# Compressed attention branch: four heads packed in 32-row strips for one transpose, with per-head value products in the shared output bank

A Trainium2 kernel in Tile, reviewed for correctness before it was run.

## The reference

~~~python
import math
import numpy as np
import jax
import jax.numpy as jnp
from jax import lax
D_MODEL = 1024
BATCH = 1
SEQ = 512
DEPTH = 2
N_A_LAYERS = DEPTH // 2
N_B_LAYERS = DEPTH - N_A_LAYERS
DN_ALPHA = (2.0 * DEPTH) ** 0.25
DN_BETA = (8.0 * DEPTH) ** -0.25
LN_EPS = 1e-5
FFN_DIM = int(math.ceil(8 * D_MODEL / 3 / 256)) * 256
SGU_HIDDEN = 4 * D_MODEL
SGU_HALF = SGU_HIDDEN // 2
SGU_GROUPS = 8
SGU_GROUP_DIM = SGU_HALF // SGU_GROUPS
SGU_CHUNK = 128
N_HEADS = 16
N_KV_GROUPS = 4
HEADS_PER_GROUP = N_HEADS // N_KV_GROUPS
HEAD_DIM = D_MODEL // N_HEADS
CMP_LEN = 32
CMP_STRIDE = 16
PHI_HIDDEN = 256
SEL_LEN = 64
SEL_TOP_N = 8
N_LOCAL_BLOCKS = 2
WINDOW = 512
NSA_Q_BLOCK = 32
N_KV_SLOTS = 6
REL_BUCKETS = 32
REL_MAX_DIST = 128
NEG = -1e30
kernel_name = 'yoco_gmlp_nsa_macaron_deepnorm'
def layer_norm(x, g, b):
    xf = x.astype(jnp.float32)
    mu = jnp.mean(xf, axis=-1, keepdims=True)
    var = jnp.mean(jnp.square(xf - mu), axis=-1, keepdims=True)
    y = (xf - mu) * lax.rsqrt(var + LN_EPS)
    return (y * g.astype(jnp.float32) + b.astype(jnp.float32)).astype(x.dtype)
def post_norm(x, sub, g, b):
    return layer_norm(DN_ALPHA * x + sub, g, b)
def swiglu(x, w1, w3, w2):
    return (jax.nn.silu(x @ w1) * (x @ w3)) @ w2
def rel_bucket(dist):
    n = jnp.maximum(dist, 0)
    max_exact = REL_BUCKETS // 2
    nf = jnp.maximum(n, 1).astype(jnp.float32)
    large = max_exact + (jnp.log(nf / max_exact) / math.log(REL_MAX_DIST / max_exact)
                         * (REL_BUCKETS - max_exact)).astype(jnp.int32)
    return jnp.where(n < max_exact, n, jnp.minimum(large, REL_BUCKETS - 1))
def chunked_sgu_mixer(x, w_in, ln_g, ln_b, w_s, b_s, w_out):
    B, S, _ = x.shape
    z = jax.nn.gelu(x @ w_in, approximate=False)
    u, v = jnp.split(z, 2, axis=-1)
    v = layer_norm(v, ln_g, ln_b)
    n_chunks = S // SGU_CHUNK
    v = v.reshape(B, n_chunks, SGU_CHUNK, SGU_GROUPS, SGU_GROUP_DIM)
    causal = jnp.tril(jnp.ones((SGU_CHUNK, SGU_CHUNK), dtype=bool))
    w = jnp.where(causal[None], w_s, jnp.zeros_like(w_s))
    mixed = jnp.einsum('gts,bnsgc->bntgc', w, v) + b_s.T[None, None, :, :, None]
    return (u * mixed.reshape(B, S, SGU_HALF)) @ w_out
def compress(kv, pe, w1, b1, w2):
    B, S, G, Dh = kv.shape
    n_sub = CMP_LEN // CMP_STRIDE
    n_chunks = S // CMP_STRIDE
    n_cmp = n_chunks - n_sub + 1
    chunks = kv.reshape(B, n_chunks, CMP_STRIDE, G, Dh)
    blocks = jnp.concatenate([chunks[:, i:i + n_cmp] for i in range(n_sub)], axis=2)
    blocks = blocks + pe[None, None, :, None, :]
    flat = blocks.transpose(0, 1, 3, 2, 4).reshape(B, n_cmp, G, CMP_LEN * Dh)
    return jax.nn.gelu(flat @ w1 + b1, approximate=False) @ w2
def nsa_shared_kv(h, kv_w, cmp_pe, cmp_w1, cmp_b1, cmp_w2):
    B, S, _ = h.shape
    kv = (h @ kv_w).reshape(B, S, N_KV_SLOTS, N_KV_GROUPS, HEAD_DIM)
    k_cmp = compress(kv[:, :, 0], cmp_pe[0], cmp_w1[0], cmp_b1[0], cmp_w2[0])
    v_cmp = compress(kv[:, :, 1], cmp_pe[1], cmp_w1[1], cmp_b1[1], cmp_w2[1])
    n_sel = S // SEL_LEN
    k_sel = kv[:, :, 2].reshape(B, n_sel, SEL_LEN, N_KV_GROUPS, HEAD_DIM).transpose(0, 3, 1, 2, 4)
    v_sel = kv[:, :, 3].reshape(B, n_sel, SEL_LEN, N_KV_GROUPS, HEAD_DIM).transpose(0, 3, 1, 2, 4)
    pad = ((0, 0), (WINDOW, 0), (0, 0), (0, 0))
    k_win = jnp.pad(kv[:, :, 4], pad)
    v_win = jnp.pad(kv[:, :, 5], pad)
    return (k_cmp, v_cmp, k_sel, v_sel, k_win, v_win)
def masked_softmax(s, mask):
    p = jax.nn.softmax(jnp.where(mask, s, NEG), axis=-1)
    return jnp.where(mask, p, 0.0)
def cmp_to_sel_overlap(n_cmp, n_sel):
    i = np.arange(n_cmp)[:, None]
    j = np.arange(n_sel)[None, :]
    ov = (i * CMP_STRIDE < (j + 1) * SEL_LEN) & (i * CMP_STRIDE + CMP_LEN > j * SEL_LEN)
    return ov.astype(np.float32)
def nsa_mixer(h, shared, w_qg, w_o, rel_table):
    k_cmp, v_cmp, k_sel, v_sel, k_win, v_win = shared
    B, S, _ = h.shape
    G, HG, Dh, QB = N_KV_GROUPS, HEADS_PER_GROUP, HEAD_DIM, NSA_Q_BLOCK
    qg = h @ w_qg
    q = qg[..., :N_HEADS * Dh].reshape(B, S, G, HG, Dh) * (Dh ** -0.5)
    gates = jax.nn.sigmoid(qg[..., N_HEADS * Dh:]).reshape(B, S, G, HG, 3)
    n_qb = S // QB
    n_cmp = k_cmp.shape[1]
    n_sel = k_sel.shape[2]
    n_top = min(SEL_TOP_N, n_sel)
    overlap = jnp.asarray(cmp_to_sel_overlap(n_cmp, n_sel))
    cmp_end = jnp.arange(n_cmp, dtype=jnp.int32) * CMP_STRIDE + (CMP_LEN - 1)
    sel_ids = jnp.arange(n_sel, dtype=jnp.int32)
    b_idx = jnp.arange(B)[:, None, None]
    g_idx = jnp.arange(G)[None, :, None]
    g_idx4 = jnp.arange(G)[None, :, None, None]
    tbl_g = rel_table.reshape(REL_BUCKETS, G, HG)
    def head_bias(dist):
        return rel_table[rel_bucket(dist)].reshape(dist.shape + (G, HG)).transpose(2, 3, 0, 1).astype(jnp.float32)
    def block(args):
        q_b, g_b, q0 = args
        t = q0 + jnp.arange(QB, dtype=jnp.int32)
        dist_c = t[:, None] - cmp_end[None, :]
        mask_c = dist_c >= 0
        s_c = jnp.einsum('bqghd,bngd->bghqn', q_b, k_cmp).astype(jnp.float32) + head_bias(dist_c)
        p_c = masked_softmax(s_c, mask_c)
        o_c = jnp.einsum('bghqn,bngd->bqghd', p_c.astype(v_cmp.dtype), v_cmp)
        imp = jnp.einsum('bghqn,nj->bgqj', p_c, overlap)
        cur = t // SEL_LEN
        valid = sel_ids[None, :] <= cur[:, None]
        forced = valid & ((sel_ids[None, :] == 0) | (sel_ids[None, :] > cur[:, None] - N_LOCAL_BLOCKS))
        imp = jnp.where(forced, -NEG, jnp.where(valid, imp, NEG))
        _, idx = lax.top_k(imp, n_top)
        flat = idx.reshape(B, G, QB * n_top)
        k_g = k_sel[b_idx, g_idx, flat].reshape(B, G, QB, n_top * SEL_LEN, Dh)
        v_g = v_sel[b_idx, g_idx, flat].reshape(B, G, QB, n_top * SEL_LEN, Dh)
        pos = (idx[..., None] * SEL_LEN + jnp.arange(SEL_LEN, dtype=jnp.int32)).reshape(B, G, QB, n_top * SEL_LEN)
        dist_s = t[None, None, :, None] - pos
        mask_s = (dist_s >= 0)[:, :, None]
        bias_s = tbl_g[rel_bucket(dist_s), g_idx4].transpose(0, 1, 4, 2, 3).astype(jnp.float32)
        s_s = jnp.einsum('bqghd,bgqkd->bghqk', q_b, k_g).astype(jnp.float32) + bias_s
        p_s = masked_softmax(s_s, mask_s)
        o_s = jnp.einsum('bghqk,bgqkd->bqghd', p_s.astype(v_g.dtype), v_g)
        k_w = lax.dynamic_slice_in_dim(k_win, q0, WINDOW + QB, axis=1)
        v_w = lax.dynamic_slice_in_dim(v_win, q0, WINDOW + QB, axis=1)
        pos_w = q0 - WINDOW + jnp.arange(WINDOW + QB, dtype=jnp.int32)
        dist_w = t[:, None] - pos_w[None, :]
        mask_w = (dist_w >= 0) & (dist_w < WINDOW) & (pos_w[None, :] >= 0)
        s_w = jnp.einsum('bqghd,bkgd->bghqk', q_b, k_w).astype(jnp.float32) + head_bias(dist_w)
        p_w = masked_softmax(s_w, mask_w)
        o_w = jnp.einsum('bghqk,bkgd->bqghd', p_w.astype(v_w.dtype), v_w)
        return g_b[..., 0:1] * o_c + g_b[..., 1:2] * o_s + g_b[..., 2:3] * o_w
    q_blocks = q.reshape(B, n_qb, QB, G, HG, Dh).swapaxes(0, 1)
    g_blocks = gates.reshape(B, n_qb, QB, G, HG, 3).swapaxes(0, 1)
    starts = jnp.arange(n_qb, dtype=jnp.int32) * QB
    out = lax.map(block, (q_blocks, g_blocks, starts))
    out = out.swapaxes(0, 1).reshape(B, S, N_HEADS * Dh)
    return out @ w_o
def setup_inputs(seed: int = 0) -> dict:
    key = jax.random.key(seed)
    ks = jax.random.split(key, 24)
    f32 = jnp.float32
    def nrm(k, shape, scale):
        return jax.random.normal(k, shape, f32) * scale
    kv_scale = jnp.array([1.0, DN_BETA, 1.0, DN_BETA, 1.0, DN_BETA], f32)[None, :, None]
    kv_w = (nrm(ks[13], (D_MODEL, N_KV_SLOTS, N_KV_GROUPS * HEAD_DIM), D_MODEL ** -0.5) * kv_scale)
    return {
        'x': nrm(ks[0], (BATCH, SEQ, D_MODEL), 1.0),
        'rel_table': nrm(ks[1], (REL_BUCKETS, N_HEADS), 0.5),
        'ln_g': 1.0 + nrm(ks[2], (DEPTH, 3, D_MODEL), 0.05),
        'ln_b': nrm(ks[3], (DEPTH, 3, D_MODEL), 0.02),
        'ffn_w1': nrm(ks[4], (DEPTH, 2, D_MODEL, FFN_DIM), D_MODEL ** -0.5),
        'ffn_w3': nrm(ks[5], (DEPTH, 2, D_MODEL, FFN_DIM), D_MODEL ** -0.5),
        'ffn_w2': nrm(ks[6], (DEPTH, 2, FFN_DIM, D_MODEL), DN_BETA * FFN_DIM ** -0.5),
        'sgu_w_in': nrm(ks[7], (N_A_LAYERS, D_MODEL, SGU_HIDDEN), D_MODEL ** -0.5),
        'sgu_ln_g': 1.0 + nrm(ks[8], (N_A_LAYERS, SGU_HALF), 0.05),
        'sgu_ln_b': nrm(ks[9], (N_A_LAYERS, SGU_HALF), 0.02),
        'sgu_w_s': nrm(ks[10], (N_A_LAYERS, SGU_GROUPS, SGU_CHUNK, SGU_CHUNK), 0.05),
        'sgu_b_s': 1.0 + nrm(ks[11], (N_A_LAYERS, SGU_GROUPS, SGU_CHUNK), 0.05),
        'sgu_w_out': nrm(ks[12], (N_A_LAYERS, SGU_HALF, D_MODEL), DN_BETA * SGU_HALF ** -0.5),
        'kv_w': kv_w.reshape(D_MODEL, N_KV_SLOTS * N_KV_GROUPS * HEAD_DIM),
        'cmp_pe': nrm(ks[14], (2, CMP_LEN, HEAD_DIM), 0.5),
        'cmp_w1': nrm(ks[15], (2, CMP_LEN * HEAD_DIM, PHI_HIDDEN), (CMP_LEN * HEAD_DIM) ** -0.5),
        'cmp_b1': nrm(ks[16], (2, PHI_HIDDEN), 0.02),
        'cmp_w2': nrm(ks[17], (2, PHI_HIDDEN, HEAD_DIM), PHI_HIDDEN ** -0.5),
        'nsa_w_qg': nrm(ks[18], (N_B_LAYERS, D_MODEL, N_HEADS * HEAD_DIM + 3 * N_HEADS), D_MODEL ** -0.5),
        'nsa_w_o': nrm(ks[19], (N_B_LAYERS, N_HEADS * HEAD_DIM, D_MODEL), DN_BETA * (N_HEADS * HEAD_DIM) ** -0.5),
    }
def reference(x, rel_table, ln_g, ln_b, ffn_w1, ffn_w3, ffn_w2, sgu_w_in, sgu_ln_g, sgu_ln_b, sgu_w_s,
              sgu_b_s, sgu_w_out, kv_w, cmp_pe, cmp_w1, cmp_b1, cmp_w2, nsa_w_qg, nsa_w_o):
    h = x
    shared = None
    for layer in range(DEPTH):
        if layer == N_A_LAYERS:
            shared = nsa_shared_kv(h, kv_w, cmp_pe, cmp_w1, cmp_b1, cmp_w2)
        h = post_norm(h, 0.5 * swiglu(h, ffn_w1[layer, 0], ffn_w3[layer, 0], ffn_w2[layer, 0]),
                      ln_g[layer, 0], ln_b[layer, 0])
        if layer < N_A_LAYERS:
            a = layer
            mix = chunked_sgu_mixer(h, sgu_w_in[a], sgu_ln_g[a], sgu_ln_b[a], sgu_w_s[a], sgu_b_s[a], sgu_w_out[a])
        else:
            bl = layer - N_A_LAYERS
            mix = nsa_mixer(h, shared, nsa_w_qg[bl], nsa_w_o[bl], rel_table)
        h = post_norm(h, mix, ln_g[layer, 1], ln_b[layer, 1])
        h = post_norm(h, 0.5 * swiglu(h, ffn_w1[layer, 1], ffn_w3[layer, 1], ffn_w2[layer, 1]),
                      ln_g[layer, 2], ln_b[layer, 2])
    return h
_drawn_inputs = setup_inputs
def setup_inputs(seed=0):
    import zlib
    import numpy as np
    out = dict(_drawn_inputs(seed))
    spreads = {}
    factors = {'rel_table': 4.711,
     'sgu_ln_g': 21.43,
     'sgu_ln_b': 51.509,
     'sgu_b_s': 5.0,
     'cmp_b1': 24.036}
    for name, (base, spread) in spreads.items():
        noise = np.random.default_rng([zlib.crc32(name.encode()), seed]).standard_normal(out[name].shape)
        drawn = base * np.exp(spread * noise) if base else spread * noise
        out[name] = jnp.asarray(drawn.astype(out[name].dtype))
    for name, factor in factors.items():
        out[name] = (out[name] * factor).astype(out[name].dtype)
    return out
~~~

## The kernel before

This version passed the check below.

Parts that the change does not touch are left out, as marked.

~~~python
import itertools
import math
from contextlib import ExitStack
import concourse.bass as bass
import concourse.tile as tile
from concourse import mybir
from concourse.masks import make_identity
from concourse._compat import with_exitstack
F32 = mybir.dt.float32
F32R = mybir.dt.float32r
AF = mybir.ActivationFunctionType
ALU = mybir.AluOpType
PSUM = bass.MemoryType.PSUM
DRAM = bass.MemoryType.DRAM
P = 128
S = 512
D = 1024
NT = S // P
KD = D // P
FFN = 2816
NF = FFN // P
SGU_HALF = 2048
NSG = SGU_HALF // P
HEADS = 16
GROUPS = 4
HG = 4
DH = 64
NCMP = 31
PHI = 256
ALPHA = (2.0 * 2) ** 0.25
EPS = 1e-5
EPS_RES = EPS / (ALPHA * ALPHA)
NEG = -1e30
NREV = 640
NB = 5
NRAW = 3
NSUM = 4
NSLAB = 24
NPLAIN = 2
TAIL = 4
NLOC = 2
WARM = 9
LAG = 3
FILL0 = (3, 3, 3, 3, 2, 2, 0, 0)
FILL = (2, 2, 2, 2, 2, 2, 2, 2)
TAGS = ("AA", "AA", "BB", "CD")
TURN = "BBD"
NK = 1
NU = 4
# ... lines 50 to 67 left out
):
    nc = tc.nc
    pool = lambda name, bufs, **kw: ctx.enter_context(tc.tile_pool(name=name, bufs=bufs, **kw))
# ... lines 71 to 76 left out
    def bank(tag, name):
        return psum.tile([P, 512], F32, tag=tag, name=name, bufs={"A": 4, "B": 2, "C": 1, "D": 1}[tag])
    ident = const.tile([P, P], F32, name="ident")
    make_identity(nc, ident)
    half_neg = const.tile([P, 1], F32, name="half_neg")
    nc.vector.memset(half_neg, -0.5)
    x_sb = const.tile([P, NT, D], F32, name="x_sb")
    xhi = const.tile([P, 4, 4, 256], F32R, name="xhi")
    xlo = const.tile([P, 4, 4, 256], F32R, name="xlo")
    def slab(name):
        return slabs.tile([P, S], F32, tag="slab", name=name, bufs=NSLAB)
    def feat_rows(x, k, c0=0, c1=S):
# ... lines 89 to 92 left out
        return x[:, kb + 2 * j, k % 4, c0 - 256 * j:c1 - 256 * j]
    def split(hi, lo, src, sub=nc.vector):
        nc.scalar.activation(hi, src, AF.Copy)
        sub.tensor_tensor(lo, src, hi.bitcast(F32), op=ALU.subtract)
    class Stream:
        def __init__(self):
# ... lines 99 to 103 left out
            self.sums_pool, self.spare = None, []
        def loads_of(self, n, local=False, back=0):
            first = len(self.loads)
            at = self.unit - back
# ... lines 108 to 126 left out
        def load(self, n=None):
            while self.loaded < (n or len(self.loads)):
# ... lines 129 to 133 left out
                if kind == 2:
                    raw = self.sums_pool.tile([P, 1024], F32, tag="sum", name=f"raw{i}", bufs=NSUM)
                else:
                    raw = stream.tile([P, 1024], F32, tag=f"raw{kind}", name=f"raw{i}", bufs=NRAW)
# ... lines 138 to 141 left out
        def retire(self, i):
            del self.raws[i]
            self.room[self.loads[i][1]] += 1
        def mark(self, first, n, pool):
            for i in range(first, first + n):
                assert i >= self.cut
# ... lines 148 to 181 left out
        def new_sums(self):
            return [self.sums_pool.tile([P, 1024], F32, tag="sum", name=f"sum{n}", bufs=NSUM) for n in (31, 24)]
        def pump(self, n=NB):
            while self.cut < len(self.jobs) and (self.cut in self.local or self.ring < n):
# ... lines 186 to 192 left out
                hi = src.tile([P, 1024], F32R, tag="whi", name=f"whi{i}", bufs=bufs)
                lo = src.tile([P, 1024], F32R, tag="wlo", name=f"wlo{i}", bufs=bufs)
# ... lines 195 to 208 left out
    ws = Stream()
    def three(ps, pairs, first, last):
        n = len(pairs)
        for i, ((ah, al), (bh, bl)) in enumerate(pairs):
# ... lines 213 to 239 left out
    def rstd_of(var, eps):
        ve = small.tile([P, 1], F32, tag="ve", name="ve")
        nc.vector.tensor_scalar(ve, var, eps, None, op0=ALU.add)
        rs = small.tile([P, 1], F32, tag="rs", name="rs")
        nc.gpsimd.tensor_tensor(rs, ve, half_neg, op=ALU.pow)
        return rs
    def load_ln(src):
        gb = []
        for i in range(4):
# ... lines 249 to 253 left out
    def ln_tile(t, acc, c, gb, last, keep):
        st = small.tile([P, 2, 6], F32, tag="st", name="st")
# ... lines 256 to 260 left out
        mv = small.tile([P, 2], F32, tag="mv", name="mv")
# ... lines 262 to 274 left out
        for h in range(2):
# ... lines 276 to 282 left out
            if keep:
                x = slab(f"xf{t}{h}")
                nc.scalar.activation(x, pt, AF.Copy)
                kept[b, t % 2] = x.rearrange("p (k m) -> p k m", k=4)
    def down(n, rows, c, src, own=None, last=False, keep=False):
        acc = [[bank(TAGS[t][h], f"acc{t}{h}") for h in range(2)] for t in range(NT)]
        def step(t, j, a, w, halves=(0, 1)):
# ... lines 290 to 321 left out
    def split_rows(pool, tiles, first):
        def rows(j):
            if j == 0:
                hi, lo = first
            else:
                hi = pool.tile([P, S], F32R, tag="shi", name="shi", bufs=TAIL + 2)
                lo = pool.tile([P, S], F32R, tag="slo", name="slo", bufs=TAIL + 2)
# ... lines 329 to 344 left out
    def combos(x, fp, own=False):
        new = lambda n: [fp.tile([P, 4, 256], F32R, tag=f"x{n}{h}", name=f"x{n}{h}", bufs=1) for h in ("hi", "lo")]
# ... lines 347 to 410 left out
    def ffn(idx, last=False, first=False, keep=False):
# ... lines 412 to 417 left out
        with tc.tile_pool(name=f"up{idx}", bufs=2, reuse_waits="tile") as fp:
# ... lines 419 to 440 left out
            def gated(_):
                tmp = fp.tile([P, 768], F32, tag="tmp", name="tmp", bufs=4)
# ... lines 443 to 455 left out
        with tc.tile_pool(name=f"dn{idx}", bufs=2, reuse_waits="tile") as fp:
            down(NF, split_rows(fp, hts, early_row(hts[0])), 0.5 / ALPHA, lnp[idx], fp, last, keep)
    def sgu(idx):
        us = [None] * NSG
        with tc.tile_pool(name="sgu", bufs=2, reuse_waits="tile") as sp:
            ws.sums_pool = sp
            for j, ps in enumerate(halves("pu")):
                us[j] = slab(f"u{j}")
                nc.scalar.activation(us[j], ps, AF.Gelu)
            t1, t2, t3, t4 = combos(lambda b, e: kept.pop((b, e)), sp, True)
            wst = sp.tile([P, 8, P], F32, tag="wst", name="wst", bufs=1)
            nc.sync.dma_start(wst, w_s)
            for g in range(8):
                nc.gpsimd.affine_select(wst[:, g, :], wst[:, g, :], pattern=[[1, P]], compare_op=ALU.is_ge,
                                        fill=0.0, base=0, channel_multiplier=-1)
            bst = sp.tile([P, 8, P], F32, tag="bst", name="bst", bufs=1)
            nc.sync.dma_start(bst, bass.AP(tensor=b_s.tensor, offset=b_s.offset, ap=[[0, P], [1, 8 * P]]))
            gb = sp.tile([P, 2, NSG], F32, tag="gb", name="gbf", bufs=1)
            nc.sync.dma_start(gb, sgu_ln)
            x = blocks_of(t1, t2, t3)
            x["t4"] = t4
            stats = sp.tile([P, NT, 4, 6], F32, tag="stats", name="stats", bufs=1)
            v = [[None] * NT for _ in range(4)]
            mvs = []
            def product(ps, b, start):
                w = [[a.rearrange("p (k c) -> p k c", k=2) for a in ws.take()] for _ in range(2)]
                for e in range(2):
                    for k in range(4):
                        cs = slice(e * P, e * P + P)
                        for i, (st, mv) in enumerate(((0, 0), (0, 1), (1, 0))):
                            nc.tensor.matmul(ps[e], b[st][:, k, cs], w[k // 2][mv][:, k % 2, :],
                                             start=start and k == 0 and i == 0, stop=k == 3 and i == 2,
                                             skip_group_check=True)
                ws.free(2)
            def new(c, t):
                v[c][t] = slab(f"v{c}{t}")
                return v[c][t]
            def done(c, t, src, scale=1.0):
                nc.scalar.activation(v[c][t], src, AF.Gelu, scale=scale)
                nc.vector.bn_stats(stats[:, t, c, :], v[c][t])
            def plus(c, t, ps):
                nc.vector.tensor_tensor(v[c][t], v[c][t], ps, op=ALU.add)
            for c in (0, 2):
                pp = [bank("A", "pv") for _ in range(2)]
                qq = [bank("B", "qv") for _ in range(2)]
                rr = [bank("CD"[e], "rv") for e in range(2)]
                product(pp, x["b11"], True)
                for e in range(2):
                    nc.scalar.activation(new(c, e), pp[e], AF.Copy)
                product(qq, x["b21"], True)
                for e in range(2):
                    plus(c, e, qq[e])
                    done(c, e, v[c][e])
                product(pp, x["t2"], False)
                for e in range(2):
                    nc.scalar.activation(new(c, 2 + e), pp[e], AF.Copy)
                product(rr, x["t1"], True)
                for e in range(2):
                    nc.scalar.activation(new(c + 1, 2 + e), rr[e], AF.Copy)
                product(pp, x["t3"], False)
                for e in range(2):
                    plus(c + 1, 2 + e, pp[e])
                    done(c + 1, 2 + e, v[c + 1][2 + e], -1.0)
                product(rr, x["b22"], False)
                for e in range(2):
                    plus(c, 2 + e, rr[e])
                    done(c, 2 + e, v[c][2 + e])
                product(pp, x["t4"], False)
                for e in range(2):
                    new(c + 1, e)
                    done(c + 1, e, pp[e], -1.0)
            ones = small.tile([P, P], F32, tag="ones", name="ones", bufs=1)
            nc.vector.memset(ones, 1.0)
            rw = [slab(f"rw{h}").rearrange("p (g t) -> p g t", g=4) for h in range(2)]
            for h in range(2):
                ps = bank("B", "prw")
                nc.tensor.matmul(ps, ones, wst[:, 4 * h:4 * h + 4, :].rearrange("p g t -> p (g t)"), start=True,
                                 stop=True)
                nc.scalar.activation(rw[h], ps.rearrange("p (g t) -> p g t", g=4), AF.Copy)
            for t in range(NT):
                mv = small.tile([P, 2], F32, tag="mvv", name="mvv", bufs=NT)
                nc.vector.bn_aggr(mv, stats[:, t, :, :])
                rs = rstd_of(mv[:, 1:2], EPS)
                nb = small.tile([P, 1], F32, tag="nb", name="nb", bufs=NT)
                nc.vector.scalar_tensor_tensor(nb, mv[:, 0:1], -1.0, rs, op0=ALU.mult, op1=ALU.mult)
                mvs.append((rs, nb))
            def normal(c):
                for t in range(NT):
                    nc.scalar.activation(v[c][t], v[c][t], AF.Identity, scale=mvs[t][0], bias=mvs[t][1])
            def mixed(j, m):
                g = j // 2
                ps = bank("B", "pm")
                for n in range(NT):
                    nc.tensor.matmul(ps[:, n * P:(n + 1) * P], v[j // 4][n][:, (j % 4) * P:(j % 4 + 1) * P],
                                     wst[:, g, :], start=True, stop=True)
                b = sp.tile([P, P], F32, tag="b", name="b")
                nc.vector.scalar_tensor_tensor(b, rw[g // 4][:, g % 4, :], gb[:, 1, j:j + 1], bst[:, g, :],
                                               op0=ALU.mult, op1=ALU.add)
                nc.vector.scalar_tensor_tensor(m.rearrange("p (n t) -> p n t", n=NT),
                                               ps.rearrange("p (n t) -> p n t", n=NT), gb[:, 0, j:j + 1],
                                               b.unsqueeze(1).to_broadcast([P, NT, P]), op0=ALU.mult, op1=ALU.add)
                return m
            def mix(j):
                m = mixed(j, sp.tile([P, S], F32, tag="m", name="m", bufs=1))
                nc.vector.tensor_tensor(us[j], us[j], m, op=ALU.mult)
            def plain(j):
                ps = bank("A", "pu")
                feat(ps, ws.take())
                ws.free()
                us[j] = slab(f"u{j}")
                nc.scalar.activation(us[j], ps, AF.Gelu)
            def pair(j):
                def out(s):
                    a, b = us[j + 2 * s], us[j + 2 * s + 1] = slab(f"u{j + 2 * s}"), slab(f"u{j + 2 * s + 1}")
                    def first_half(ps):
                        nc.scalar.activation(b[:, :256], ps, AF.Gelu, scale=-1.0)
                        nc.scalar.activation(a, a, AF.Gelu)
                    return a, b[:, 256:], lambda: nc.scalar.activation(b[:, 256:], b[:, 256:], AF.Gelu,
                                                                       scale=-1.0), first_half
                double(x, out)
# ... lines 576 to 587 left out
            for j in range(8, NSG - 2):
                mix(j)
            first = early_row(us[0])
            ms = [mixed(j, slab("m")) for j in range(NSG - 2, NSG)]
            for j, m in zip(range(NSG - 2, NSG), ms):
                plain(j)
                nc.vector.tensor_tensor(us[j], us[j], m, op=ALU.mult)
            ws.sums_pool = None
        with tc.tile_pool(name="dnsgu", bufs=2, reuse_waits="tile") as sp:
            down(NSG, split_rows(sp, us, first), 1.0 / ALPHA, lnp[idx], sp, keep=True)
    v_dr = dram.tile([P, NT, 1024], F32, name="v_dr")
    k_dr = dram.tile([2, 2, 2, P, S], F32, name="k_dr")
    rev_dr = dram.tile([HEADS, NREV], F32, name="rev_dr")
    skew_dr = [dram.tile([P, NREV], F32, name=f"skew_dr{h}") for h in range(HEADS)]
    kc, vc = [], []
    def rel_bias(kp):
        rl = small.tile([32, HEADS], F32, tag="rl", name="rl", bufs=1)
        nc.sync.dma_start(rl, rel)
        oh = kp.tile([P, D], F32, tag="cw", name="oh", bufs=4)
        nc.sync.dma_start(oh[:32, :S], onehot)
        ps = bank("A", "prel")
        nc.tensor.matmul(ps[:HEADS, :], rl, oh[:32, :S], start=True, stop=True)
        rv = kp.tile([P, D], F32, tag="cw", name="rv", bufs=4)
        nc.vector.memset(rv[:HEADS, :NREV], NEG)
        nc.vector.tensor_copy(rv[:HEADS, :S], ps[:HEADS, :])
        nc.sync.dma_start(rev_dr[:, :], rv[:HEADS, :NREV])
        for h in range(HEADS):
            row = rev_dr[h:h + 1, :]
            nc.sync.dma_start(skew_dr[h][:, :],
                              bass.AP(tensor=row.tensor, offset=row.offset, ap=[[0, P], [1, NREV]]))
    def shared_kv():
        kvc = pool("kvc", 1)
        kc.extend(kvc.tile([P, GROUPS, 32], F32R, name=f"kc{i}") for i in range(2))
        vc.append(kvc.tile([P, GROUPS, 2, DH], F32R, name="vc"))
        with tc.tile_pool(name="kv", bufs=2, reuse_waits="tile") as kp:
            pe = kp.tile([P, 2, 2, 16], F32, tag="pe", name="pe", bufs=1)
            nc.sync.dma_start(pe, cmp_pe)
            b1 = kp.tile([P, 2, 2], F32, tag="b1", name="b1", bufs=1)
            nc.sync.dma_start(b1, cmp_b1)
            w2 = kp.tile([P, 2, 2, P], F32, tag="w2", name="w2", bufs=1)
            for kv in range(2):
                nc.sync.dma_start(w2[:, kv], cmp_w2[kv])
            us = [ws.take() for _ in range(4)]
            for t in range(NT):
                ps = bank("A", "pv")
                tokmajor(ps, us, t)
                vv = kp.tile([P, 8, 2, DH], F32R, tag="vv", name="vv")
                split(vv[:, :, 0, :], vv[:, :, 1, :], ps.rearrange("p (c d) -> p c d", c=8))
                nc.sync.dma_start(v_dr[:, t, :], vv.rearrange("p c h d -> p (c h d)").bitcast(F32))
            ws.free(4)
            rel_bias(kp)
            fls = []
            for kv in range(2):
                fl = kp.tile([P, 16, GROUPS, NCMP], F32, tag="fl", name="fl")
                fls.append(fl)
                for gp in range(2):
                    ps = bank("A", "pc")
                    feat(ps, ws.take())
                    ws.free()
                    for e in range(2):
                        r = slice(e * DH, e * DH + DH)
                        for par in range(2):
                            src = ps[r, :].rearrange("p (n j b) -> p b j n", j=8, b=2)[:, par]
                            o = slice(par * DH, par * DH + DH)
                            for jh in range(2):
                                nc.vector.tensor_tensor(
                                    fl[o, 8 * jh:8 * jh + 8, 2 * gp + e, :], src[:, :, jh:jh + NCMP],
                                    pe[r, kv, par, 8 * jh:8 * jh + 8].unsqueeze(2).to_broadcast([DH, 8, NCMP]),
                                    op=ALU.add)
            for br in range(2):
                for gp in range(2):
                    ps = bank("A", "pk")
                    feat(ps, ws.take())
                    ws.free()
                    hi = kp.tile([P, 512], F32R, tag="hi", name="khi")
                    lo = kp.tile([P, 512], F32R, tag="lo", name="klo")
                    split(hi, lo, ps)
                    nc.sync.dma_start(k_dr[br, gp, 0], hi.bitcast(F32))
                    nc.sync.dma_start(k_dr[br, gp, 1], lo.bitcast(F32))
            NC4 = GROUPS * NCMP
            for kv in range(2):
                flat = fls[kv].rearrange("p j g n -> p j (g n)")
                pss = [bank("B", "ph"), bank("B", "ph")]
                for q in range(4):
                    cw = kp.tile([P, D], F32, tag="cw", name="cw", bufs=4)
                    nc.sync.dma_start(cw, cmp_w1[kv, q])
                    cv = cw.rearrange("p (j m) -> p j m", j=4)
                    for j in range(4):
                        for m in range(2):
                            nc.tensor.matmul(pss[m][:, :NC4], cv[:, j, m * P:(m + 1) * P], flat[:, 4 * q + j, :],
                                             start=q == 0 and j == 0, stop=q == 3 and j == 3)
                hid = []
                for m in range(2):
                    hd = kp.tile([P, NC4], F32, tag="hd", name="hd", bufs=4)
                    nc.scalar.activation(hd, pss[m][:, :NC4], AF.Gelu, bias=b1[:, kv, m:m + 1])
                    hid.append(hd)
                ps = bank("C", "pc2")
                if kv == 0:
                    for m in range(2):
                        nc.tensor.matmul(ps[:, :NC4], w2[:, 0, m, :], hid[m], start=m == 0, stop=m == 1)
                    pv = ps[:, :NC4].rearrange("p (g n) -> p g n", g=GROUPS)
                    for d, c in ((slice(0, NCMP), slice(0, NCMP)), (slice(NCMP, 32), slice(NCMP - 1, NCMP))):
                        split(kc[0][:, :, d], kc[1][:, :, d], pv[:, :, c])
                else:
                    for g in range(GROUPS):
                        for m in range(2):
                            nc.tensor.matmul(ps[:NCMP, g * DH:(g + 1) * DH], hid[m][:, g * NCMP:(g + 1) * NCMP],
                                             w2[:, 1, m, 0:DH], start=m == 0, stop=m == 1)
                    split(vc[0][:NCMP, :, 0, :], vc[0][:NCMP, :, 1, :],
                          ps[:NCMP, :GROUPS * DH].rearrange("p (g d) -> p g d", g=GROUPS))
    def nsa(idx):
        with tc.tile_pool(name="nsa", bufs=2, reuse_waits="tile") as ap:
            qs = [None] * HEADS
            def queries(j, ps):
                for e in range(2):
                    r, o = slice(e * DH, e * DH + DH), slice(DH - e * DH, P - e * DH)
                    q = ap.tile([P, S], F32R, tag="qs", name=f"qs{2 * j + e}", bufs=8)
                    nc.scalar.activation(q[r, :], ps[r, :], AF.Copy, scale=DH ** -0.5)
                    nc.vector.scalar_tensor_tensor(q[o, :], ps[r, :], DH ** -0.5, q[r, :].bitcast(F32),
                                                   op0=ALU.mult, op1=ALU.subtract)
                    qs[2 * j + e] = q
            us = [ws.take() for _ in range(3)]
            pss = [bank("A", "pq") for _ in range(3)]
            for c0 in (0, 256):
                for u, ps in zip(us, pss):
                    feat(ps, u, c0, c0 + 256)
            ws.free(3)
            gt = slab("gt")
            nc.scalar.activation(gt, pss[0], AF.Copy)
            pg = bank("B", "pgt")
            for t in range(NT):
                nc.tensor.transpose(pg[:, t * P:(t + 1) * P], gt[:, t * P:(t + 1) * P], ident)
            gates = ap.tile([P, 3, HEADS, NT], F32, tag="gates", name="gates", bufs=1)
            nc.scalar.activation(gates.rearrange("p b h t -> p t h b"),
                                 pg.rearrange("p (t c) -> p t c", t=NT)[:, :, :3 * HEADS]
                                 .rearrange("p t (h b) -> p t h b", b=3), AF.Exp, scale=-1.0)
            nc.vector.tensor_scalar(gates, gates, 1.0, 1.0e37, op0=ALU.add, op1=ALU.min)
            nc.vector.reciprocal(gates, gates)
            nc.gpsimd.affine_select(gates[:, 0, :, 0], gates[:, 0, :, 0], pattern=[[0, HEADS]],
                                    compare_op=ALU.is_ge, fill=0.0, base=-31, channel_multiplier=1)
            queries(0, pss[1])
            queries(1, pss[2])
            env = {}
            def load_group(g):
                gp, r0 = g // 2, (g % 2) * DH
                ks, vt, ub = [], [], []
                for hh in range(HG):
                    u = slab("u")
                    sk = skew_dr[g * HG + hh][:, :]
                    nc.sync.dma_start(u, bass.AP(tensor=sk.tensor, offset=sk.offset + P - 1,
                                                 ap=[[NREV - 1, P], [1, S]]))
                    ub.append(u)
                for br in range(2):
                    kk = []
                    for hl in range(2):
                        k = ap.tile([P, 32 * (1 - br) + S], F32R, tag=f"k{br}{hl}", name=f"k{br}{hl}", bufs=NK)
                        if br == 0:
                            nc.gpsimd.tensor_copy(k[:, :32], kc[hl][:, g, :].bitcast(F32))
                        for half in range(2):
                            nc.sync.dma_start(k[half * DH:half * DH + DH, 32 * (1 - br):].bitcast(F32),
                                              k_dr[br, gp, hl, r0:r0 + DH, :])
                        kk.append(k)
                    ks.append(kk)
                    v = ap.tile([P, NT, P], F32R, tag=f"v{br}", name=f"v{br}", bufs=2)
                    c0 = (br * GROUPS + g) * P
                    nc.sync.dma_start(v.bitcast(F32), v_dr[:, :, c0:c0 + P])
                    vt.append(v)
                env[g] = ks, vt, ub
            def stats():
                return (small.tile([P, HG], F32, tag="mn", name="mn"), small.tile([P, HG], F32, tag="sm", name="sm"))
            def inverse(sm):
                rc = small.tile([P, HG], F32, tag="rc", name="rc")
                nc.vector.reciprocal(rc, sm)
                return rc
            def score(g, qt, br, store):
                ks, vt, ub = env[g]
                qc = slice(qt * P, (qt + 1) * P)
                nk, ni = (qt + 1) * P, 8 * qt + 7
                j0 = 384 - P * qt + 31
                cmp = br == 1
                joint = cmp and 32 + nk <= S
                c0 = 32 if cmp else 0
                mn, sm = stats()
                pr = []
                if cmp:
                    mnc, smc = stats()
                    pc = ap.tile([P, HG, 32], F32, tag="pc", name="pc", bufs=3)
                    if not joint:
                        psc = bank("A", "psc")
                def head(hh):
                    q = qs[g * HG + hh]
                    ps = bank("A", "pss")
                    for i in range(2):
                        k = ks[br - 1][i]
                        if joint:
                            nc.tensor.matmul(ps[:, :32 + nk], q[:, qc], k[:, :32 + nk], start=i == 0, stop=i == 1)
                        else:
                            nc.tensor.matmul(ps[:, :nk], q[:, qc], k[:, c0:c0 + nk], start=i == 0, stop=i == 1)
                            if cmp:
                                nc.tensor.matmul(psc[:, hh * 32:hh * 32 + 32], q[:, qc], k[:, :32],
                                                 start=i == 0, stop=i == 1)
                    p = slab("p")
                    m0 = 32 if joint else 0
                    nc.vector.tensor_tensor_reduce(
                        out=p[:, :nk], in0=ps[:, m0:m0 + nk], in1=ub[hh][:, S - nk:S], op0=ALU.add, op1=ALU.min,
                        scale=-1.0, scalar=3.0e38, accum_out=mn[:, hh:hh + 1])
                    nc.scalar.activation(p[:, :nk], p[:, :nk], AF.Exp, bias=mn[:, hh:hh + 1], scale=-1.0,
                                         accum_out=sm[:, hh:hh + 1])
                    pr.append(p)
                    if cmp:
                        src = ps[:, :ni] if joint else psc[:, hh * 32:hh * 32 + ni]
                        nc.vector.tensor_tensor_reduce(
                            out=pc[:, hh, :ni], in0=src, in1=ub[hh][:, j0:j0 + 16 * (ni - 1) + 1:16], op0=ALU.add,
                            op1=ALU.min, scale=-1.0, scalar=3.0e38, accum_out=mnc[:, hh:hh + 1])
                    if hh < HG - 1:
                        return
                    rc = inverse(sm)
                    for i in range(HG):
                        h = g * HG + i
                        nc.gpsimd.tensor_scalar(pr[i][:, :nk], pr[i][:, :nk], rc[:, i:i + 1],
                                                gates[:, br, h, qt:qt + 1], op0=ALU.mult, op1=ALU.mult)
                    if cmp:
                        nc.gpsimd.tensor_tensor(pc[:, :, :ni], pc[:, :, :ni],
                                                mnc.unsqueeze(2).to_broadcast([P, HG, ni]), op=ALU.subtract)
                        nc.scalar.activation(pc[:, :, :ni], pc[:, :, :ni], AF.Exp, scale=-1.0)
                        nc.vector.tensor_reduce(smc, pc[:, :, :ni], axis=mybir.AxisListType.X, op=ALU.add)
                        rc = inverse(smc)
                        sc = small.tile([P, HG], F32, tag="sc", name="sc")
                        nc.gpsimd.tensor_tensor(sc, rc, gates[:, 0, g * HG:(g + 1) * HG, qt], op=ALU.mult)
                        nc.gpsimd.tensor_tensor(pc[:, :, :ni], pc[:, :, :ni],
                                                sc.unsqueeze(2).to_broadcast([P, HG, ni]), op=ALU.mult)
                    store[g, qt, br] = pr, pc if cmp else None
                return [lambda hh=hh: head(hh) for hh in range(HG)]
            po_of = {}
            turns = itertools.cycle(TURN)
            outs = []
            def o_rows(x, g, qt):
                b, k, c = g // 2 + 2 * (qt // 2), 2 * (g % 2), (qt % 2) * P
                return x[:, b, k:k + 2, c:c + P]
            def flush(g, qt):
                po = po_of.pop((g, qt))
                qc = slice(qt * P, (qt + 1) * P)
                ol = slab("ol")[:DH, :]
                nc.scalar.activation(ol, po[DH:P, :], AF.Copy)
                o = ap.tile([P, 2, P], F32, tag="o", name="o", bufs=13)
                view = lambda a: a.rearrange("p (j e q) -> p j e q", j=2, e=2)
                for e in range(2):
                    nc.vector.tensor_tensor(o[e * DH:e * DH + DH], view(po[0:DH, :])[:, :, e, :],
                                            view(ol)[:, :, e, :], op=ALU.add)
                outs.append((g, qt, o))
                if g == GROUPS - 1:
                    for g_, qc_, o_ in outs:
                        split(o_rows(xhi, g_, qc_), o_rows(xlo, g_, qc_), o_, nc.gpsimd)
                    outs.clear()
            def value(g, qt, br, store):
                if br == 1:
                    po_of[g, qt] = bank("C", "po")
                po = po_of[g, qt]
                pr, pc = store.pop((g, qt, br))
                ni = 8 * qt + 7
                pts = {}
                def turn(kb):
                    n = ni if kb < 0 else P
                    pt = bank(next(turns), "pt")
                    for hh in range(HG):
                        src = pc[:, hh, :n] if kb < 0 else pr[hh][:, kb * P:(kb + 1) * P]
                        nc.tensor.transpose(pt[:n, hh * P:(hh + 1) * P], src, ident)
                    th = ap.tile([P, S], F32R, tag="th", name="th")
                    tl = ap.tile([P, S], F32R, tag="tl", name="tl")
                    split(th[:n, :], tl[:n, :], pt[:n, :])
                    pts[kb] = th[:n, :], tl[:n, :]
                def add(kb):
                    first, last = br == 1 and kb < 0, br == 2 and kb == qt
                    th, tl = pts.pop(kb)
                    v = vc[0][:ni, g].rearrange("p h d -> p (h d)") if kb < 0 else env[g][1][br - 1][:, kb, :]
                    nc.tensor.matmul(po, v, th, start=first, stop=False)
                    nc.tensor.matmul(po, v, tl, start=False, stop=last)
                    if last:
                        flush(g, qt)
                lo = -1 if br == 1 else 0
                steps = [lambda: turn(lo)]
                steps += [lambda kb=kb: (turn(kb), add(kb - 1)) for kb in range(lo + 1, qt + 1)]
                steps.append(lambda: add(qt))
                return steps
            def fill(j):
                hold = {}
                def step(k):
                    if k == 0:
                        hold["ps"], hold["w"] = bank("A", "pq"), ws.take()
                    hi, lo = (w.rearrange("p (k m) -> p k m", k=KD) for w in hold["w"])
                    three(hold["ps"].rearrange("p (j n) -> p j n", j=2),
                          [((hi[:, k, :], lo[:, k, :]), (feat_rows(xhi, k), feat_rows(xlo, k)))],
                          k == 0, k == KD - 1)
                    if k == KD - 1:
                        ws.free()
                        queries(j, hold["ps"])
                return [lambda k=k: step(k) for k in range(KD)]
            def merge(*lists):
                order = sorted(((i + 0.5) / len(l), li, i) for li, l in enumerate(lists) for i in range(len(l)))
                for _, li, i in order:
                    lists[li][i]()
            blocks = [(g, qt, br) for g in range(GROUPS) for qt in range(NT) for br in (1, 2)]
            store = {}
            filler = {}
            for g in range(GROUPS - 1):
                steps = fill(2 * g + 2) + fill(2 * g + 3)
                at = 0
                for i in range(8):
                    n = (FILL0 if g == 0 else FILL)[i]
                    filler[8 * g + i] = steps[at:at + n]
                    at += n
            load_group(0)
            for i in range(len(blocks) + LAG):
# ... lines 901 to 907 left out
                merge(*lists)
                if i % 8 == 3 and i // 8 < GROUPS - 1:
                    load_group(i // 8 + 1)
            rows = lambda j: lambda t: tuple(feat_rows(x, j, t * P, (t + 1) * P) for x in (xhi, xlo))
            down(KD, rows, 1.0 / ALPHA, lnp[idx], keep=True)
    xf = x_sb.rearrange("p t (e c) -> p (t e) c", e=2)
    zero = slab("zero").bitcast(mybir.dt.bfloat16)[:, :S]
    nc.vector.memset(zero, 0.0)
    idle = bank("D", "idle")
    for _ in range(WARM):
        nc.tensor.matmul(idle, zero[:, :P], zero, start=True, stop=True)
    plan_ffn()
    plan_sgu()
# ... lines 921 to 927 left out
    def first_unit(i, h):
        sl = slice(h * 512, (h + 1) * 512)
        nc.sync.dma_start(ws.raws[i][:, sl], wall[i][:, sl])
    def first_x(k):
# ... lines 932 to 944 left out
    def split_x(k):
        split(feat_rows(xhi, k), feat_rows(xlo, k), xf[:, k, :].rearrange("p (j n) -> p j n", j=2))
    for k in range(2):
        split_x(k)
# ... lines 949 to 951 left out
    ws.pump()
    ffn(0, first=True, keep=True)
    sgu(1)
    ffn(2, keep=True)
    shared_kv()
    ffn(3)
    nsa(4)
    ffn(5, last=True)
def _buckets():
    import numpy as np
# ... lines 962 to 968 left out
def _layout(i):
# ... lines 970 to 978 left out
    def ffn(l, j):
# ... lines 980 to 982 left out
        return [up.reshape(-1, P, 1024), rows(i["ffn_w2"][l, j])]
    kv = i["kv_w"].reshape(D, 6, 256)
    qg = i["nsa_w_qg"][0]
    gate = np.concatenate([qg[:, D:], np.zeros((D, P - 3 * HEADS), np.float32)], 1)
# ... lines 987 to 998 left out
    units += ffn(0, 1)
    units += [chunks(np.concatenate([kv[:, 3], kv[:, 5]], 1))]
    units += [cols(kv[:, s]) for s in (0, 1, 2, 4)]
    units += ffn(1, 0)
    units += [cols(gate), cols(qg[:, :D]), rows(i["nsa_w_o"][0])]
    units += ffn(1, 1)
    x = i["x"][0]
    return dict(
# ... lines 1007 to 1016 left out
        cmp_w2=np.concatenate([i["cmp_w2"]] * 2, 2).reshape(2, 2, P, P).transpose(0, 2, 1, 3),
        cmp_pe=np.concatenate([i["cmp_pe"].reshape(2, 16, 2, DH).transpose(3, 0, 2, 1)] * 2, 0),
        cmp_b1=i["cmp_b1"].reshape(2, 2, P).transpose(2, 0, 1),
    )
def kernel(**inputs):
    import numpy as np
    import concourse.bacc as bacc
    from concourse.bass_utils import run_bass_kernel_spmd
    nc = bacc.Bacc("TRN2", target_bir_lowering=False, num_devices=1, dynamic_dma_scratch_size=1024)
    arrays, args = {}, []
    for name, a in _layout({k: np.asarray(v) for k, v in inputs.items()}).items():
        a = np.ascontiguousarray(a)
        arrays[f"in_{name}_dram"] = a
        args.append(nc.dram_tensor(f"in_{name}_dram", a.shape, mybir.dt.from_np(a.dtype), kind="ExternalInput").ap())
    args.append(nc.dram_tensor("out_0_dram", (NT, P, D), F32, kind="ExternalOutput").ap())
# ... lines 1032 to 1036 left out
~~~

## The change

The compressed branch used four small transposes per block, plus a 512-column split and product over only 7 to 31 rows. The change pads each head's compressed probabilities to 32 slots, so one 128x128 transpose turns all four heads, and it replicates the compressed values at partitions 0, 32, 64 and 96. Each head then multiplies its own 32-row strip into its own 128 columns of the `po` bank. The selected and window products go on accumulating over the whole bank as before.

~~~diff
--- before.py
+++ after.py
@@ -677,10 +677,20 @@
                             nc.tensor.matmul(pss[m][:, :NC4], cv[:, j, m * P:(m + 1) * P], flat[:, 4 * q + j, :],
                                              start=q == 0 and j == 0, stop=q == 3 and j == 3)
                 hid = []
                 for m in range(2):
-                    hd = kp.tile([P, NC4], F32, tag="hd", name="hd", bufs=4)
-                    nc.scalar.activation(hd, pss[m][:, :NC4], AF.Gelu, bias=b1[:, kv, m:m + 1])
+                    bias = b1[:, kv, m:m + 1]
+                    if kv == 0:
+                        hd = kp.tile([P, NC4], F32, tag="hd", name="hd")
+                        nc.scalar.activation(hd, pss[m][:, :NC4], AF.Gelu, bias=bias)
+                    else:
+                        hd = slab("hd").rearrange("p (g h n) -> p g h n", g=GROUPS, h=HG)
+                        nc.gpsimd.memset(hd, 0.0)
+                        src = pss[m][:, :NC4].rearrange("p (g n) -> p g n", g=GROUPS)
+                        for g in range(GROUPS):
+                            nc.scalar.activation(hd[:, g, :, :NCMP],
+                                                 src[:, g, :].unsqueeze(1).to_broadcast([P, HG, NCMP]), AF.Gelu,
+                                                 bias=bias)
                     hid.append(hd)
                 ps = bank("C", "pc2")
                 if kv == 0:
                     for m in range(2):
@@ -690,12 +700,12 @@
                         split(kc[0][:, :, d], kc[1][:, :, d], pv[:, :, c])
                 else:
                     for g in range(GROUPS):
                         for m in range(2):
-                            nc.tensor.matmul(ps[:NCMP, g * DH:(g + 1) * DH], hid[m][:, g * NCMP:(g + 1) * NCMP],
+                            nc.tensor.matmul(ps[:, g * DH:(g + 1) * DH], hid[m][:, g].rearrange("p h n -> p (h n)"),
                                              w2[:, 1, m, 0:DH], start=m == 0, stop=m == 1)
-                    split(vc[0][:NCMP, :, 0, :], vc[0][:NCMP, :, 1, :],
-                          ps[:NCMP, :GROUPS * DH].rearrange("p (g d) -> p g d", g=GROUPS))
+                    split(vc[0][:, :, 0, :], vc[0][:, :, 1, :],
+                          ps[:, :GROUPS * DH].rearrange("p (g d) -> p g d", g=GROUPS))
     def nsa(idx):
         with tc.tile_pool(name="nsa", bufs=2, reuse_waits="tile") as ap:
             qs = [None] * HEADS
             def queries(j, ps):
@@ -771,8 +781,9 @@
                 pr = []
                 if cmp:
                     mnc, smc = stats()
                     pc = ap.tile([P, HG, 32], F32, tag="pc", name="pc", bufs=3)
+                    nc.gpsimd.memset(pc, 0.0)
                     if not joint:
                         psc = bank("A", "psc")
                 def head(hh):
                     q = qs[g * HG + hh]
@@ -846,23 +857,32 @@
                 pr, pc = store.pop((g, qt, br))
                 ni = 8 * qt + 7
                 pts = {}
                 def turn(kb):
-                    n = ni if kb < 0 else P
                     pt = bank(next(turns), "pt")
-                    for hh in range(HG):
-                        src = pc[:, hh, :n] if kb < 0 else pr[hh][:, kb * P:(kb + 1) * P]
-                        nc.tensor.transpose(pt[:n, hh * P:(hh + 1) * P], src, ident)
                     th = ap.tile([P, S], F32R, tag="th", name="th")
                     tl = ap.tile([P, S], F32R, tag="tl", name="tl")
-                    split(th[:n, :], tl[:n, :], pt[:n, :])
-                    pts[kb] = th[:n, :], tl[:n, :]
+                    if kb < 0:
+                        nc.tensor.transpose(pt[:, :P], pc.rearrange("p h n -> p (h n)"), ident)
+                        th, tl, pt = th[:, :P], tl[:, :P], pt[:, :P]
+                    else:
+                        for hh in range(HG):
+                            nc.tensor.transpose(pt[:, hh * P:(hh + 1) * P], pr[hh][:, kb * P:(kb + 1) * P], ident)
+                    split(th, tl, pt)
+                    pts[kb] = th, tl
                 def add(kb):
-                    first, last = br == 1 and kb < 0, br == 2 and kb == qt
+                    last = br == 2 and kb == qt
                     th, tl = pts.pop(kb)
-                    v = vc[0][:ni, g].rearrange("p h d -> p (h d)") if kb < 0 else env[g][1][br - 1][:, kb, :]
-                    nc.tensor.matmul(po, v, th, start=first, stop=False)
-                    nc.tensor.matmul(po, v, tl, start=False, stop=last)
+                    if kb < 0:
+                        for hh in range(HG):
+                            r = slice(32 * hh, 32 * hh + ni)
+                            v, o = vc[0][r, g].rearrange("p h d -> p (h d)"), po[:, hh * P:(hh + 1) * P]
+                            nc.tensor.matmul(o, v, th[r, :], start=True, stop=False, skip_group_check=True)
+                            nc.tensor.matmul(o, v, tl[r, :], start=False, stop=False, skip_group_check=True)
+                        return
+                    v = env[g][1][br - 1][:, kb, :]
+                    nc.tensor.matmul(po, v, th, start=False, stop=False, skip_group_check=True)
+                    nc.tensor.matmul(po, v, tl, start=False, stop=last, skip_group_check=True)
                     if last:
                         flush(g, qt)
                 lo = -1 if br == 1 else 0
                 steps = [lambda: turn(lo)]
~~~

## The check

The check is the build for the chip, then a run in the instruction-level simulator with its race detector on. The run must end, and the outputs must be finite and agree with the reference within bounds. The ways it can end:

A. it passes
B. a data race: two accesses to the same memory (SBUF, PSUM or DRAM) that nothing orders, a PSUM bank conflict among them
C. a semaphore race: a wait that different increments can meet, or an increment or clear that is not ordered with a wait and can change what the wait sees
D. deadlock or hang: instructions wait on each other for ever, whether the build finds the cycle, the simulator stops, or the run times out
E. NaN or inf turns up in an output or on the way
F. wrong values: finite, but they differ from the reference by more than the check allows
G. a read of memory that was never written or still holds another tile's data, or an access out of bounds
H. the build refuses the kernel: no space, an operand or instruction that the hardware rules do not allow, or a check of the builder such as low-precision accumulation
I. the chip stops the program with an error

## The review, before the run

**Least trusted: the start flags on `po`.** `po` is one bank, `[P, 512]` fp32. For `kb < 0` the new `add` runs, for each `hh`:

`nc.tensor.matmul(o, v, th[r, :], start=True, ...)`, then the `tl` product with `start=False`, where `o` is `po[:, hh * P:(hh + 1) * P]`.

The Trainium skill, in "PSUM — Partial Sum Buffer", says a starting matmul clears the written-bits of the whole 2 KiB bank in every quadrant it writes, not only those of its own columns. The output covers all 128 partitions, so all four quadrants are cleared each time.

| after | columns with bit set | data present |
|---|---|---|
| hh=0, th and tl | 0–127 | head 0 |
| hh=1 | 128–255 | heads 0, 1 |
| hh=2 | 256–383 | heads 0, 1, 2 |
| hh=3 | 384–511 | all four |

Each head's own pair is right, because its `tl` product follows while its bits are still set. The next instruction into the bank is `add(0)`: `nc.tensor.matmul(po, v, th, start=False, ...)` over all 512 columns. Columns 384–511 accumulate. Columns 0–383 have clear bits and are overwritten, so the compressed output of heads 0, 1 and 2 is lost.

This happens for every `g` and `qt`, so 12 of 16 heads lose their `o_c` term. The old code had one start over the full bank (`start=first`), which was correct. `skip_group_check=True` silences the group check on these groups. A start only on `hh == 0` would have worked, since later heads would find clear bits and overwrite.

Size of the error: `cmp_b1` and `cmp_pe` are common to all blocks, so averaging does not remove `v_cmp`. It is roughly 0.4 to 0.5, and the gate is near one half. Through `w_o` this is on the order of 0.1 against a residual of 1.4. The final norms do not remove it, and the result stays finite.

**Row strips sharing a bank.** The four heads use row groups 0, 32, 64 and 96 and all write `po`. The same page reports collisions on the chip when different row tiles write one bank and quadrant together. The simulator may treat PE as in order, so some chance goes to B. A start partition of 96 is legal by the TensorE page, with a little left for H.

**Checked and found safe**
- `hd` as a slab: 512 columns = 4 x 4 x 32. The Pool memset precedes four ScalarE writes of `[P, 4, 31]`, and Tile orders them through the same tile. Two more slabs of 24 are live only in `shared_kv`.
- The `kv == 0` `hd` tiles now default to 2 buffers, and two are made.
- Compressed value matmul: lhsT `[128, 128]`, rhs `[128, 64]`, output `ps[:, g * DH:(g + 1) * DH]`. Each group finishes before the next starts, and nothing accumulates later, so clearing bits there is harmless.
- `vc[0]` is now written on all 128 partitions. Row 32h+31 comes from a zero column.
- `pc`: `memset(pc, 0.0)` covers slots from `ni` to 31 before any head writes. The transpose reads no unwritten bytes.
- `pc` slots: one per two blocks, consumed three blocks later, so two are live against `bufs=3`.
- `th[:, :P]`: only the written columns are read. Operands `vc[0][r]` and `th[r]` start on the same partition.
- The transpose gives row 32*hh+n, which matches `r` and the replicated `vc`.
- `flush` still follows the last product with `br == 2 and kb == qt`.
- Semaphores are Tile's, and no new manual waits appear.

Chances: A 7%, B 8%, C 1%, D 2%, E 1%, F 72%, G 1%, H 7%, I 1%.

Forecast: F

## The result

The version failed with a data race.

~~~text
PsumBankConflict: PSUM bank conflict (core 0): PE WRITE(po_14402) and the earlier PE WRITE(po_14402) both use PSUM bank 7, partitions 0-31, and nothing orders them: the earlier instruction is PE instruction #9244 and engine PE is only synchronized with PE instructions through #9225. PSUM collision: two Tensor Engine matmuls from different row tiles (stationary operands at SBUF partitions 0 and 32, tiling mode 32x128) write the same PSUM bank quadrant (partitions 0-127 and 0-127) without ordering. The PE array runs different row tiles of one tiling mode concurrently; on trn2 this is NRT error 1004 (PSUM_COLLISION) at 4 or more fp32 columns per matmul and silently wrong sums at 1-2 columns. Order the two with a semaphore wait, or put them on different banks. (neuron-cc's scheduler fences such pairs, in a pass concourse does not run; Tile serializes the accesses to each PSUM bank.)
Prior Instruction I-14434 :  PE Matmult wait:S[DVE_49]>=1456 out=[dt.float32@po_14402_set:[[512, 128], [1, 128]]] in=[dt.float32r@tl_14411_set:[[512, 7], [1, 128]], dt.float32r@vc_9791_set:[[512, 7], [1, 128]]] start_tensor_calc=False stop_tensor_calc=False tile_size=(32, 128) tile_position=(0, 0) 
Current Instruction I-14435 :  PE Matmult out=[dt.float32@po_14402_set+128:[[512, 128], [1, 128]]] in=[dt.float32r@th_14410_set+16384:[[512, 7], [1, 128]], dt.float32r@vc_9791_set+16384:[[512, 7], [1, 128]]] start_tensor_calc=True stop_tensor_calc=False tile_size=(32, 128) tile_position=(32, 0) 
~~~

## Why

The fault is in the `kb < 0` branch of the new `add`:

`r = slice(32 * hh, 32 * hh + ni)`
`v, o = vc[0][r, g].rearrange("p h d -> p (h d)"), po[:, hh * P:(hh + 1) * P]`

Head `hh` takes both operands from the strip starting at partition `32 * hh`. The start partition picks the row tile, so the heads use row tiles 0, 32, 64 and 96. The stationary operand has 128 columns, so every product writes all 128 partitions. All of them write `po`, which is one bank. The heads' columns are disjoint, but the conflict is judged by bank and quadrant.

The message matches heads 0 and 1:

- Both operands span 7 partitions, so `ni = 8 * qt + 7` is 7 and `qt` is 0. Group `g` starts `g * 128` elements into a 512-element row of `vc[0]`; the `vc_9791_set` offsets are 0 and 16384, both multiples of 512, so `g` is 0.
- The earlier instruction reads `tl` at partition 0 with `start_tensor_calc=False`. That is the `tl` product of `hh = 0`, on `tile_position=(0, 0)`.
- The current one reads `th_14410_set+16384`. A row is 512 elements, so this is partition 32. It writes `po` at +128 with start set: the `th` product of `hh = 1`, on `tile_position=(32, 0)`.

The earlier one carries `wait:S[DVE_49]>=1456`, which fits VectorE having written `tl` in `split`. The current one carries no wait. Its `th` comes from ScalarE, and the `hh = 0` product of `th` already needed that. PE is synchronised with itself only through #9225, and the earlier product is #9244. Program order on PE does not count, because row tiles of one tiling mode run concurrently. The report is therefore a PSUM bank conflict.

The kernel before did not have this. Its compressed product read `vc[0][:ni, g]` and `th[:n, :]`, both from partition 0, so its two products shared one row tile.

The message says Tile serialises the accesses to each bank, yet no wait stands between these two. The evidence does not show why.

No repair is shown. The smallest supported one is to restore the old `turn` and `add`: four transposes into `pt[:n, hh * P:(hh + 1) * P]`, then two full-width products from `vc[0][:ni, g]`, with start only on the first. Every compressed product then sits on row tile 0, which is a cure. The combination with the new padding is not run.

A different bank per head is hard to find: the tags A, B, C and D already take 4 + 2 + 1 + 1 = 8 banks. To keep the packed transpose, `th` and `tl` could be laid out block-diagonally with zeros elsewhere. One 128-row product per half would then cover all four heads against the replicated `vc` (not run).

`skip_group_check=True` neither orders nor separates anything. The `hd` slab, the zeroing of `pc`, the replication of `vc` and the packed transpose itself do not conflict. They only make the strips available.

A second fault remains by reading. `start=True` for each head clears the bank's written-bits, so `add(0)` should overwrite heads 0 to 2. The run stopped before any output was compared, so this is not run. Waits between the heads would leave it in place. Restoring the single full-width start removes it.

## On a chip

It would do harm on a chip. The Trainium skill, in "PSUM — Partial Sum Buffer", reports measured collisions between TensorE writes from different row tiles of one tiling mode into one bank and quadrant, with error 1004 at 4 or more fp32 columns. These products write 128 columns each, and the tool message states the same limit.

## The review in hindsight

The review described this cause but chose F. It wrote "The four heads use row groups 0, 32, 64 and 96 and all write `po`" and cited the collision rule. It then set it aside with "The simulator may treat PE as in order, so some chance goes to B." That was assumed without checking, although the check runs with a race detector.

The code showed the hazard before any run. Consecutive trips of `for hh in range(HG)` issue products on different row tiles into one `po`. No line between them makes PE wait for its own earlier product; that Tile added no such wait either is shown by the message, not by the printed code.

Order of failure also mattered. The conflict arises between `hh = 0` and `hh = 1` of a block, while the lost partial sums would show only when outputs are compared. Even with both faults real, the race comes first.

"A start only on `hh == 0` would have worked" is true of the written-bits alone, since it leaves the row tiles sharing the bank. The start-flag argument itself follows the written-bits rule, but no run here reached it.

## What to carry to other kernels

When a change moves matmul operands to partition strips at 0, 32, 64 or 96, list the PSUM bank and quadrants each strip writes. Different row tiles of one tiling mode writing one bank and quadrant need a wait or an explicit drain between them, or separate banks; disjoint columns and program order on PE do not help. Where several groups open in one bank and a later product accumulates over all of it, also check that no later start clears an earlier group's written-bits.
